# Rescheduling the preparation of the four Winograd activation combinations (h_diff, h_neg, x_low and their rounding) over the last nine halves of the first phase

A Trainium2 kernel in raw Bass, reviewed for correctness before it was run.

## The reference

~~~python
import math
import jax, jax.numpy as jnp
from jax import lax
import numpy as np
D_MODEL = 2048
BATCH = 1
SEQ = 512
DEPTH = 1
DEC_BATCH = 8
DEC_SEQ = 8
PAST_LEN = 4096
PAGE_SIZE = 128
CONV_DIM = D_MODEL
CONV_WIDTH = 3
GLA_HEADS = 4
GLA_DK_TOT = D_MODEL // 2
GLA_DV_TOT = D_MODEL
GLA_DK = GLA_DK_TOT // GLA_HEADS
GLA_DV = GLA_DV_TOT // GLA_HEADS
GLA_RANK = 16
GLA_TAU = 16.0
GLA_CHUNK = 64
NORM_EPS = 1e-6
SPLITS = (D_MODEL, D_MODEL, CONV_DIM, CONV_DIM, CONV_DIM, CONV_DIM,
          GLA_DK_TOT, GLA_DK_TOT, GLA_DV_TOT, GLA_DV_TOT, GLA_RANK)
IN_WIDTH = 2 * D_MODEL + 4 * CONV_DIM + 2 * GLA_DK_TOT + 2 * GLA_DV_TOT + GLA_RANK
kernel_name = "hybrid_shortconv_gla_step"
def rmsnorm(x, g):
    x32 = x.astype(jnp.float32)
    y = x32 * lax.rsqrt(jnp.mean(x32 * x32, axis=-1, keepdims=True) + NORM_EPS)
    return (y * g.astype(jnp.float32)).astype(x.dtype)
def gla_chunked(q, k, v, log_a, s0):
    B, L, H, K = q.shape
    V = v.shape[-1]
    c = math.gcd(L, GLA_CHUNK)
    n = L // c
    def blocks(t):
        return jnp.moveaxis(t.astype(jnp.float32).reshape(B, n, c, H, t.shape[-1]), 1, 0)
    mask = jnp.tril(jnp.ones((c, c), dtype=bool))[None, :, :, None, None]
    def step(S, inp):
        qc, kc, vc, ac = inp
        b = jnp.cumsum(ac, axis=1)
        diff = b[:, :, None] - b[:, None, :]
        decay = jnp.exp(jnp.where(mask, diff, -jnp.inf))
        scores = jnp.sum(qc[:, :, None] * kc[:, None, :] * decay, axis=-1)
        o_intra = jnp.einsum('btsh,bshv->bthv', scores, vc)
        o_inter = jnp.einsum('bthk,bhkv->bthv', qc * jnp.exp(b), S)
        b_last = b[:, -1]
        k_dec = kc * jnp.exp(b_last[:, None] - b)
        S_new = jnp.exp(b_last)[..., None] * S + jnp.einsum('bshk,bshv->bhkv', k_dec, vc)
        return S_new, o_intra + o_inter
    S_fin, o = lax.scan(step, s0.astype(jnp.float32), (blocks(q), blocks(k), blocks(v), blocks(log_a)))
    o = jnp.moveaxis(o, 0, 1).reshape(B, L, H, V)
    return o, S_fin
def mixer_layer(x, conv_buf, gla_state, norm_g, w_in, conv_w, w_alpha2, b_alpha,
                gla_norm_g, w_branch_a, w_branch_b, w_out):
    B, L, _ = x.shape
    h = rmsnorm(x, norm_g)
    proj = jnp.einsum('bld,dp->blp', h, w_in)
    idx = np.cumsum(SPLITS)[:-1].tolist()
    ga, gb, cB, cC, cx, cg, q, k, v, gg, lr = jnp.split(proj, idx, axis=-1)
    u = cC * cx
    u_pad = jnp.concatenate([conv_buf.astype(u.dtype), u], axis=1)
    conv = u_pad[:, 0:L] * conv_w[0]
    for j in range(1, CONV_WIDTH):
        conv = conv + u_pad[:, j:j + L] * conv_w[j]
    za = cB * conv * jax.nn.silu(cg)
    branch_a = jnp.einsum('blc,cd->bld', za, w_branch_a)
    new_buf = u_pad[:, L:]
    qh = q.reshape(B, L, GLA_HEADS, GLA_DK) * (GLA_DK ** -0.5)
    kh = k.reshape(B, L, GLA_HEADS, GLA_DK)
    vh = v.reshape(B, L, GLA_HEADS, GLA_DV)
    a_logit = (jnp.einsum('blr,rk->blk', lr, w_alpha2) + b_alpha).astype(jnp.float32)
    log_a = (jax.nn.log_sigmoid(a_logit) / GLA_TAU).reshape(B, L, GLA_HEADS, GLA_DK)
    o, S_new = gla_chunked(qh, kh, vh, log_a, gla_state)
    o = rmsnorm(o, gla_norm_g).astype(x.dtype)
    zb = o.reshape(B, L, GLA_DV_TOT) * jax.nn.silu(gg)
    branch_b = jnp.einsum('blv,vd->bld', zb, w_branch_b)
    merged = jax.nn.sigmoid(ga) * branch_a + jax.nn.sigmoid(gb) * branch_b
    x = x + jnp.einsum('bld,de->ble', merged, w_out)
    return x, new_buf, S_new
def setup_inputs(seed: int = 0) -> dict:
    key = jax.random.key(seed)
    ks = jax.random.split(key, 16)
    f32 = jnp.float32
    x_prompt = jax.random.normal(ks[0], (BATCH, SEQ, D_MODEL), f32)
    x_sample = jax.random.normal(ks[1], (DEC_BATCH, DEC_SEQ, D_MODEL), f32)
    state_conv = jax.random.normal(ks[2], (DEPTH, DEC_BATCH, CONV_WIDTH - 1, CONV_DIM), f32)
    state_gla = 0.5 * jax.random.normal(ks[3], (DEPTH, DEC_BATCH, GLA_HEADS, GLA_DK, GLA_DV), f32)
    norm_g = 1.0 + 0.02 * jax.random.normal(ks[4], (DEPTH, D_MODEL), f32)
    w_in = jax.random.normal(ks[5], (DEPTH, D_MODEL, IN_WIDTH), f32) * D_MODEL ** -0.5
    conv_w = jax.random.normal(ks[6], (DEPTH, CONV_WIDTH, CONV_DIM), f32) * CONV_WIDTH ** -0.5
    w_alpha2 = jax.random.normal(ks[7], (DEPTH, GLA_RANK, GLA_DK_TOT), f32) * GLA_RANK ** -0.5
    b_alpha = 0.01 * jax.random.normal(ks[8], (DEPTH, GLA_DK_TOT), f32)
    gla_norm_g = 1.0 + 0.02 * jax.random.normal(ks[9], (DEPTH, GLA_DV), f32)
    w_branch_a = jax.random.normal(ks[10], (DEPTH, CONV_DIM, D_MODEL), f32) * CONV_DIM ** -0.5
    w_branch_b = jax.random.normal(ks[11], (DEPTH, GLA_DV_TOT, D_MODEL), f32) * GLA_DV_TOT ** -0.5
    w_out = jax.random.normal(ks[12], (DEPTH, D_MODEL, D_MODEL), f32) * D_MODEL ** -0.5
    final_norm_g = 1.0 + 0.02 * jax.random.normal(ks[13], (D_MODEL,), f32)
    return {"x_prompt": x_prompt, "x_sample": x_sample, "state_conv": state_conv,
            "state_gla": state_gla, "norm_g": norm_g, "w_in": w_in, "conv_w": conv_w,
            "w_alpha2": w_alpha2, "b_alpha": b_alpha, "gla_norm_g": gla_norm_g,
            "w_branch_a": w_branch_a, "w_branch_b": w_branch_b, "w_out": w_out,
            "final_norm_g": final_norm_g}
def reference(x_prompt, x_sample, state_conv, state_gla, norm_g, w_in, conv_w, w_alpha2,
              b_alpha, gla_norm_g, w_branch_a, w_branch_b, w_out, final_norm_g):
    xp = x_prompt
    xs = x_sample
    Bp = x_prompt.shape[0]
    conv_p, gla_p, conv_s, gla_s = [], [], [], []
    for l in range(DEPTH):
        params = (norm_g[l], w_in[l], conv_w[l], w_alpha2[l], b_alpha[l], gla_norm_g[l],
                  w_branch_a[l], w_branch_b[l], w_out[l])
        buf0 = jnp.zeros((Bp, CONV_WIDTH - 1, CONV_DIM), xp.dtype)
        s0 = jnp.zeros((Bp, GLA_HEADS, GLA_DK, GLA_DV), jnp.float32)
        xp, bp, sp = mixer_layer(xp, buf0, s0, *params)
        xs, bs, ss = mixer_layer(xs, state_conv[l], state_gla[l], *params)
        conv_p.append(bp)
        gla_p.append(sp)
        conv_s.append(bs)
        gla_s.append(ss)
    y_prompt = rmsnorm(xp, final_norm_g)
    y_sample = rmsnorm(xs, final_norm_g)
    return (y_prompt, y_sample, jnp.stack(conv_p), jnp.stack(gla_p), jnp.stack(conv_s), jnp.stack(gla_s))
_drawn_inputs = setup_inputs
def setup_inputs(seed=0):
    import zlib
    import numpy as np
    out = dict(_drawn_inputs(seed))
    spreads = {}
    factors = {'b_alpha': 8.0, 'gla_norm_g': 8.0, 'final_norm_g': 2.773}
    for name, (base, spread) in spreads.items():
        noise = np.random.default_rng([zlib.crc32(name.encode()), seed]).standard_normal(out[name].shape)
        drawn = base * np.exp(spread * noise) if base else spread * noise
        out[name] = __import__('jax').numpy.asarray(drawn.astype(out[name].dtype))
    for name, factor in factors.items():
        out[name] = (out[name] * factor).astype(out[name].dtype)
    return out
~~~

## The kernel before

This version passed the check below.

Parts that the change does not touch are left out, as marked.

~~~python
from contextlib import ExitStack
import concourse.bass as bass
from concourse import mybir
ALU = mybir.AluOpType
ACT = mybir.ActivationFunctionType
AX_X = mybir.AxisListType.X
F32 = mybir.dt.float32
F32R = mybir.dt.float32r
U8 = mybir.dt.uint8
P = 128
EPS = 1e-6
TAU = 16.0
LEVELS = [64, 32, 16, 8, 4, 2, 1]
NLEVEL = len(LEVELS) + 1
STEPS = ["k"] * 2 + ["q"] * 2 + ["v"] * 4
NSTEP = len(STEPS)
NHALF = 2 * NSTEP
GATE_UNITS = 8
AT_LOGITS = 0
AT_KD = (7, 8, 9)
AT_LEVEL = (8, 9, 10, 11, 12, 13, 14, 15)
AT_V = (10, 12, 14, 16)
AT_SEQ = (18, 19, 20, 21, 22, 23, 24, 25)
AT_CHUNK = (17, 18, 19, 20, 26)
AT_MEAN = (18, 19, 20, 21, 27)
PRODUCTS = ("a11 b11", "s1 t1", "s2 t2", "a12 b21", "s3 t3", "s4 b22", "a22 t4")
NPROD = len(PRODUCTS)
STORED = ("b11", "t3", "b21", "b22", "t1", "t2", "t4")
RING = 3
SOURCE = ("a11", "a21", "a11", "a12", "a21", "a12", "a22")
SLOTS = (("y11", 0, 1, "y21", 2, "y22", 3),
         ("y12", "y11", 0, 1, "y21", 2, "y22"),
         (3, "y12", "y11", 0, 1, "y21", 2))
SPLIT_SLOT = (0, 4, 6, 8, 10, 11, 12)
FIRST = [(kind, m) for m in range(8) for kind in ("c", "x", "b", "g")]
FIRST += [("o", m) for m in range(8)]
FIRST += [("ga", m) for m in range(GATE_UNITS // 2, 8)] + [("gb", m) for m in range(8)]
PAIRS_G, PAIRS_B = len(FIRST), 8
U_X = 4 * 8
PAIR_A, PAIR_B = PAIRS_G, PAIRS_G + PAIRS_B
NPAIR = PAIRS_G + 2 * PAIRS_B
NG = NPAIR * NPROD
def hybrid_kernel(nc, x_prompt, x_sample, state_conv, state_gla, norm_g, w_in, conv_w, w_alpha2,
# ... lines 44 to 46 left out
    D = x_prompt.shape[2]
    TP = x_prompt.shape[1]
    NS, LS = x_sample.shape[0], x_sample.shape[1]
    TS = NS * LS
    T = TP + TS
    H, DK, DV = state_gla.shape[2:]
    RANK = w_alpha2.shape[1]
    KT = D // P
    NT = TP // P
    KK, VV = DK // P, DV // P
    CH = KT // H
    UNIT = KT * P
    LR_LO = 32
    G_S = TP // 2
    KH = KT // 2
    SCALED_BY_DVE, SCALED_BY_ACT = (0, 1, 2), (3, 4)
    HALF = T // 2
    LAST = T - P
    S0 = P - TS
    NB = NT + NS
# ... lines 67 to 80 left out
    zt_d = nc.dram_tensor("zt_d", [2, NPROD, P, KH, HALF], F32, kind="Internal").ap()
    o_d = nc.dram_tensor("o_d", [KT, P, T], F32, kind="Internal").ap()
    c_d = nc.dram_tensor("c_d", [P, KT * 2 * NS + 64], F32, kind="Internal").ap()
    gate_d = nc.dram_tensor("gate_d", [2, KT, P, T], F32, kind="Internal").ap()
    ma_d = nc.dram_tensor("ma_d", [KT, P, T], F32, kind="Internal").ap()
    mg_d = nc.dram_tensor("mg_d", [KT - KH - 2, P, T], F32, kind="Internal").ap()
    ctx = ExitStack()
    with ctx:
# ... lines 89 to 91 left out
        ctx.enter_context(nc.sbuf_tensor("arena", [P, arena_bytes // 4], F32))
# ... lines 93 to 106 left out
        HU = KH * P
# ... lines 108 to 141 left out
        act_x = put("act_x", [P, 4, 2, KH, HALF], F32R)
        x_f32 = nc.alloc_sbuf_tensor_at("x_f32", [P, 4, 2, KH, HALF], F32, offset=g_at)
        QUARTER = 2 * KH * HALF * 4
        arena_end = base + arena_bytes
# ... lines 146 to 193 left out
        acc = [ctx.enter_context(nc.psum_tensor(f"acc{n}", [P, 1024], F32)) for n in range(2)]
        bank = ctx.enter_context(nc.psum_tensor("bank", [P, 4, 512], F32))
# ... lines 196 to 200 left out
        NVEC = cgla + VV
        G4 = 4
        NXT = (NT + 1) * (KT // G4)
        S = {}
        def sem(name):
            S[name] = ctx.enter_context(nc.semaphore(name))
# ... lines 207 to 240 left out
        PER_BUF = {"a11": 2, "a22": 2, "a21": 1, "a12": 1}
        w_sum, part_hi, part_lo, prod_done = (sem(n) for n in ("w_sum", "part_hi", "part_lo", "prod_done"))
        x_raw, x_hi, x_lo = sem("x_raw"), sem("x_hi"), sem("x_lo")
        blk_in = [sem(f"blk_in{p}") for p in range(NPROD)]
        part_saved, c11_read, c12_read, c22_read, c21_act, c21_dve = (
# ... lines 246 to 257 left out
        START = 1
        block = ctx.enter_context(nc.Block())
        U_BODY = 1
        U_O = U_BODY + H * NSTEP + GATE_UNITS
        NH = 2 * (U_O - 1)
        NCH = NT + 1
# ... lines 264 to 272 left out
        def wait_turn(eng, s, value):
            eng.wait_ge(s, value)
            eng.sem_inc(passed, 1)
        def load_unit(sp, u, src, par):
            if not isinstance(u, int) or u >= 2:
# ... lines 278 to 290 left out
        def subtract_lo(dve, u, par):
            dve.wait_ge(hi_ready, u + 1)
            nc.vector.tensor_tensor(w_lo[par][:, :], raw[par][:, :], w_hi[par][:, :].bitcast(F32),
                                    ALU.subtract).then_inc(lo_ready, 1)
        PASSES = ((0, 0), (0, 1), (1, 0))
        def y_of(k, b, j):
# ... lines 297 to 311 left out
        def slot_of(slot, b, f32=False):
            if isinstance(slot, int):
                return (x_f32 if f32 else act_x)[:, slot, 1 - b, :, :]
            kh, j = int(slot[1]) - 1, int(slot[2]) - 1
            return (y_f32 if f32 else act_y)[:, kh * KH:(kh + 1) * KH, b, j * HALF:(j + 1) * HALF]
# ... lines 317 to 353 left out
        def _(sp):
# ... lines 355 to 390 left out
            for u in range(NPAIR):
# ... lines 392 to 400 left out
                elif u == 1:
                    sp.wait_ge(half_done, NH - 2)
                else:
                    sp.wait_ge(part_lo, NPROD * (u - 2) + 6)
# ... lines 405 to 414 left out
                if u == 0:
                    sp.wait_ge(half_done, NH - 2)
                else:
                    sp.wait_ge(part_lo, NPROD * (u - 1) + 5)
# ... lines 419 to 438 left out
        def _(pool):
# ... lines 440 to 468 left out
            pool.wait_ge(c_out, 32)
            for h in range(NH):
                i = head_at(h, 2)
                if i is not None and i + 1 < H:
# ... lines 473 to 497 left out
                if h % 2 == 0 and t >= 0:
                    pool.wait_ge(half_saved, h)
                    pool.dma_start(gate_d[0, t], mix_tile[:, 1, :]).then_inc(extra_out, 16)
            pool.wait_ge(half_saved, NH)
            pool.dma_start(gate_d[0, GATE_UNITS - 1], mix_tile[:, 1, :]).then_inc(extra_out, 16)
            pool.wait_ge(st_out[0], 16 * (NS // 2) * H)
# ... lines 504 to 533 left out
            def load_gate(f, t):
                pool.dma_start(gate_tile[:, t % 2, :], gate_d[f, t]).then_inc(gate_in[t % 2], 16)
            pool.wait_ge(half_done, NH)
            pool.wait_ge(x_lo, 3)
            pool.dma_start(state_c, c_d[:, 0:KT * 2 * NS]).then_inc(c_in, 16)
# ... lines 539 to 596 left out
        def queries(tokens, l):
            if l == len(LEVELS):
                return tokens
            B = LEVELS[l]
            return tokens.rearrange("p (c n) -> p c n", n=2 * B)[:, :, B:2 * B]
        def row_blocks(g):
            W = TS // 2
# ... lines 604 to 614 left out
        def _(act):
            A = nc.scalar.activation
# ... lines 617 to 736 left out
            def level_exp(i, l):
                act.wait_ge(lvl_diff, i * len(LEVELS) + l + 1)
                for half, sign in ((0, -1), (1, 1)):
                    B = LEVELS[l]
# ... lines 741 to 753 left out
                A(dec[:, :, :], dec[:, :, :], ACT.Exp, scale=-1.0).then_inc(act_self, 1)
                act.wait_ge(act_self, i + 1)
                A(dec[:, :, :], dec[:, :, :], ACT.Ln, bias=1.0).then_inc(soft_part, 1)
            def decays(i):
                act.wait_ge(cum_ready, i + 1)
                if i:
                    act.wait_ge(seq_upd, i * NS)
                    act.wait_ge(chunk_mm, (i - 1) * NCH + NT)
                A(decay_end[:, :, 0:NT], prompt_blocks(cum, P)[:, :, :, P - 1], ACT.Exp, scale=1 / TAU)
                A(decay_end[:, :, NT:NB], sample_blocks(cum, LS)[:, :, :, LS - 1], ACT.Exp, scale=1 / TAU)
                A(qe[:, :, :], cum[:, :, :], ACT.Exp, scale=1 / TAU).then_inc(eb_ready, 1)
            for h in range(NH):
                if h:
                    save_half(h - 1)
                i = head_at(h, AT_LOGITS + 1)
                if i is not None:
                    abs_logits(i)
                i, c = bit_at(h - 1, AT_MEAN)
                if i is not None:
                    root(h, i, c)
                i, c = bit_at(h - 1, AT_CHUNK[:NT])
                if i is not None:
                    chunk_outputs(i, c)
                i = head_at(h - 1, AT_SEQ[-1])
                if i is not None:
                    act.wait_ge(seq_mm, i * NS + NS)
                    A(q_state[:, :], b_smp, ACT.Copy).then_inc(inter_saved, 1)
                i, n = bit_at(h - 1, AT_KD)
                if i is not None:
                    save_kd(i, n)
                i, m = bit_at(h - 1, AT_V)
                if i is not None:
                    save_v(i, m)
                    if m == VV - 1:
                        seq_values(i)
                i, j = bit_at(h, AT_SEQ)
                if i is not None:
                    seq_round(i, j)
                i, l = bit_at(h, AT_LEVEL[:-1])
                if i is not None:
                    level_exp(i, l)
                i = head_at(h, AT_LOGITS + 1)
                if i is not None:
                    softplus(i)
                i = head_at(h, AT_KD[0] - 1)
                if i is not None:
                    act.wait_ge(kd_diff, i + 1)
                    A(mix_tile[:, :, :], mix_tile[:, :, :], ACT.Exp, scale=-1 / TAU).then_inc(kd_exp, 1)
                i = head_at(h, AT_V[0])
                if i is not None:
                    decays(i)
                if h % 2 == 0 and h + 2 < NH:
                    u = h // 2 + 2
                    round_hi(act, u, u % 2, u // 2 + 1)
                if h == NH - 2:
                    split_hi(0)
                if h - NH in (-5, -4, -2, -1):
                    q = {-5: 0, -4: 1, -2: 2, -1: 3}[h - NH]
                    act.wait_ge(x_raw, q + 1)
                    A(act_x[:, q, 1, :, :], x_f32[:, q, 0, :, :], ACT.Copy).then_inc(x_hi, 1)
            act.wait_ge(half_done, NH)
            split_hi(1)
            save_half(NH - 1)
            def save(u, b, dst, p):
                act.wait_ge(prod_done, NPROD * u + p + 1)
                A(dst[:, :], psum_of(u)[b], ACT.Copy).then_inc(part_saved, 1)
            def gate(u, n, j, c):
                dst = mix[u % 2][:, n, j * HALF:(j + 1) * HALF]
                if c is None:
                    act.wait_ge(prod_done, NPROD * u + NPROD)
                    A(dst, psum_of(u)[1], ACT.Sigmoid, scale=-1.0).then_inc(c21_act, 1)
                else:
                    act.wait_ge(c, u + 1)
                    A(dst, dst, ACT.Sigmoid, scale=-1.0 if n else 1.0).then_inc(act_self, 1)
            def sigmoid(u, k, n, src):
                z = closed_before(u)
                if k < 3:
                    act.wait_ge(added, 3 * z + k + 1)
                else:
                    act.wait_ge(prod_done, NPROD * u + NPROD)
                if 4 * z + k >= 2:
                    act.wait_ge(sig_read, 4 * z + k - 1)
                A(sig[:, k % 2, :], src, ACT.Sigmoid, scale=-1.0 if n else 1.0).then_inc(sig_set, 1)
            def save_tails(r):
                act.wait_ge(tail_turned, r + 1)
                if r:
                    act.wait_ge(tail_out, 16 * 8)
                for b in range(4):
                    ins = A(tail_rows[b], acc[1][0:2 * NS + 2, b * 2 * P:(b + 1) * 2 * P], ACT.Copy)
                ins.then_inc(tail_saved, 1)
            def merged_hi(t):
                if t < KT - 2:
                    act.wait_ge(mixed[t % 2], PAIRS_B + min(t // 2 + 1, PAIRS_B - 1))
                    if t >= KH:
                        act.wait_ge(mg_in, 16 * (KT - KH - 2))
                else:
                    act.wait_ge(mixed[t % 2], 2 * PAIRS_B)
                q = 2 * (t // KH)
                A(act_x[:, q:q + 2, 1, t % KH, :], merged_raw(t), ACT.Copy).then_inc(mix_hi, 1)
            for u in range(NPAIR):
                kind = FIRST[u][0] if u < PAIR_A else "branch"
                last = FIRST[u - 1][0] if 0 < u <= PAIR_A else "branch"
                for p in range(NPROD):
                    g = u * NPROD + p
                    if p == 1:
                        if u:
                            act.wait_ge(c11_read, u)
                        else:
                            act.wait_ge(o_ready, NCH * H)
                        save(u, 1, e1, 0)
                    if p == 2:
                        if u:
                            act.wait_ge(c22_read, u)
                        save(u, 2, e5, 1)
# ... lines 868 to 894 left out
                    for h, start in ((1, PAIR_A), (2, PAIR_B)):
                        if g - (start - 1) * NPROD in SPLIT_SLOT:
                            q = SPLIT_SLOT.index(g - (start - 1) * NPROD)
                            act.wait_ge(blk_in[q], 16 * h)
                            A(slot_of(SLOTS[h][q], 0), slot_of(SLOTS[h][q], 1, True), ACT.Copy).then_inc(x_hi, 1)
                    if g == NG - 2:
                        act.wait_ge(raw_in[1], 16 * (U_O // 2 + 1))
# ... lines 902 to 946 left out
        def _(pe):
# ... lines 948 to 958 left out
            WARM = (40, 10, 8, 5, 0)
# ... lines 960 to 1105 left out
            def mean(h, i, c):
# ... lines 1107 to 1109 left out
                nc.tensor.matmul(half_bank[h % 2][:, HALF:HALF + w], mean_w[:, :], ssq[:, 0:w], start=True, stop=True
                                 ).then_inc(mean_mm, 1)
            for h in range(NH):
                u, j = U_BODY + h // 2, h % 2
                par = u % 2
# ... lines 1115 to 1151 left out
            def turn_tails(r):
# ... lines 1153 to 1155 left out
                else:
                    pe.wait_ge(half_saved, NH)
                for q in range(KH):
                    t = r * 4 + q % 4 + q // 4 * KH
# ... lines 1160 to 1221 left out
        def _(dve):
            V = nc.vector
            for sm in (lo_ready, out_sum):
                dve.sem_inc(sm, START)
            V.memset(eps[:, :], EPS).then_inc(eps_set, 1)
            count = [0]
# ... lines 1228 to 1252 left out
                V.scalar_tensor_tensor(out=x_rows[0:n, t, :], in0=x_rows[0:n, t, :], scalar=stat[0:n, 24 + t:25 + t],
                                       in1=g_rows[0:n, :], op0=ALU.mult, op1=ALU.mult).then_inc(x_scaled, 1)
            scale_rows(0)
            for t in range(NT + 1):
                if t < NT:
                    scale_rows(t + 1)
                if t == 1:
                    dve.wait_ge(hi_ready, 1)
                    lr_w = w_hi[0][:, :].rearrange("p (k c) -> p k c", k=KT)
                    V.tensor_tensor(lr_w[:, :, LR_LO:LR_LO + RANK],
                                    raw[0][:, :].rearrange("p (k c) -> p k c", k=KT)[:, :, 0:RANK],
                                    lr_w[:, :, 0:RANK].bitcast(F32), ALU.subtract).then_inc(lo_ready, 1)
                n = P if t < NT else TS
                for g in range(KT // G4):
                    dve.wait_ge(h_hi, t * (KT // G4) + g + 1)
                    hk = act_y[:, g * G4:(g + 1) * G4, :, t * P:t * P + n]
                    V.tensor_tensor(hk[:, :, 1, :],
                                    acc[g // 2][:, g % 2 * 512:g % 2 * 512 + G4 * n].rearrange("p (k t) -> p k t", k=G4),
                                    hk[:, :, 0, :].bitcast(F32), ALU.subtract).then_inc(h_lo, 1)
            subtract_lo(dve, 1, 1)
            dve.wait_ge(const_in, 16 * 6)
            V.tensor_copy(masks[:, :, :].rearrange("p l t -> p (l t)"),
                          mix_tile[:, :, :].rearrange("p a t -> p (a t)")[:, 0:NLEVEL * P])
            dve.wait_ge(cst_t, 1)
            link(V.tensor_copy(cvec[:, 0:NVEC], bank[:, 1, 256:256 + NVEC]))
            V.tensor_scalar(cvec[:, NVEC:NVEC + VV], cvec[:, cgla:cgla + VV], -1.0, None, ALU.mult)
            V.tensor_copy(conv_state[:, :, :].rearrange("p k r -> p (k r)"), bank[:, 1, 0:KT * 2 * NS]
                          ).then_inc(cst_ready, 1)
            dve.wait_ge(lr_saved, 1)
            lr_p, lr_s = lr_t[:, 0:TP].rearrange("p (c t) -> p c t", c=NT), lr_t[:, TP:T]
            V.tensor_tensor(lr_p, lr_p, lr_parts(1)[0], ALU.add)
            V.tensor_tensor(lr_s, lr_s, lr_parts(1)[1], ALU.add).then_inc(lr_sum, 1)
            def split_lo(g):
                u, p = g // NPROD, g % NPROD
                dve.wait_ge(part_hi, g + 1)
                V.tensor_tensor(ring_lo[g % RING][:, :], piece_of[SOURCE[p]][u % 2][:, :],
                                ring_hi[g % RING][:, :].bitcast(F32), ALU.subtract).then_inc(part_lo, 1)
            def add_pieces(g):
                u, p = g // NPROD, g % NPROD
                a11, a21, a12, a22 = (piece_of[name][u % 2][:, :] for name in ("a11", "a21", "a12", "a22"))
                if p == 1:
                    dve.wait_ge(piece_in["a21"][0], 16 * (u + 1))
                    dve.wait_ge(piece_in["a22"][u % 2], 16 * (u // 2 + 1))
                    ins = V.tensor_tensor(a21, a21, a22, ALU.add)
                else:
                    dve.wait_ge(w_sum, sums_before(g) - 1)
                    dve.wait_ge(part_lo, u * NPROD + {2: 1, 4: 2, 5: 4}[p])
                if p == 2:
                    ins = V.tensor_tensor(a11, a11, a21, ALU.add)
                if p == 4:
                    ins = V.tensor_tensor(a21, a11, a22, ALU.subtract)
                if p == 5:
                    ins = V.tensor_tensor(a12, a12, a11, ALU.add)
                ins.then_inc(w_sum, 1)
            def h_of(kh, j, b):
                return act_y[:, kh * KH:(kh + 1) * KH, b, j * HALF:(j + 1) * HALF].bitcast(F32)
            def h_diff(q, a, b):
                low, high = x_f32[:, q, 0, :, :], x_f32[:, q, 1, :, :]
                V.tensor_tensor(high, h_of(*a, 0), h_of(*b, 0), ALU.subtract)
                link(V.tensor_tensor(low, h_of(*a, 1), h_of(*b, 1), ALU.subtract))
                link(V.tensor_tensor(low, low, high, ALU.add))
                dve.sem_inc(x_raw, 1)
            def h_neg(q, t, b):
                low = x_f32[:, q, 0, :, :]
                link(V.scalar_tensor_tensor(out=low, in0=x_f32[:, t, 0, :, :], scalar=-1.0, in1=h_of(*b, 0),
                                            op0=ALU.mult, op1=ALU.subtract))
                link(V.tensor_tensor(low, low, h_of(*b, 1), ALU.subtract))
                dve.sem_inc(x_raw, 1)
            def x_low(q):
                V.tensor_tensor(act_x[:, q, 0, :, :], x_f32[:, q, 0, :, :], act_x[:, q, 1, :, :].bitcast(F32),
                                ALU.subtract).then_inc(x_lo, 1)
            def level_diff(i, l):
                B = LEVELS[l]
                ins = None
                if l:
                    dve.wait_ge(gram_done, i * NLEVEL + l)
                for view, ok in ((prompt_blocks, True), (sample_blocks, 2 * B <= LS)):
                    if ok:
                        c = view(cum, 2 * B)
                        for kk in range(KK):
                            ref = c[:, kk, :, B - 1:B].to_broadcast(list(c[:, kk].shape))
                            ins = V.tensor_tensor(view(dec, 2 * B)[:, kk], c[:, kk], ref, ALU.subtract)
                ins.then_inc(lvl_diff, 1)
            def level_mult(i, l):
                B = LEVELS[l]
                tt = T if 2 * B <= LS else TP
                if l == 0:
                    dve.wait_ge(half_saved, NHALF * i + 8)
                dve.wait_ge(lvl_exp, i * len(LEVELS) + l + 1)
                for half, src in ((0, 1), (1, 0)):
                    for kk in range(KK):
                        a = dec[:, kk, 0:tt].rearrange("p (c n) -> p c n", n=2 * B)[:, :, half * B:(half + 1) * B]
                        b = qk[:, src, kk, 0:tt].rearrange("p (c n) -> p c n", n=2 * B)[:, :, half * B:(half + 1) * B]
                        ins = V.tensor_tensor(a, a, b, ALU.mult)
                ins.then_inc(lvl_ready, 1)
            def level_merge(i, l):
                if l == 0:
                    if i:
                        dve.wait_ge(chunk_mm, (i - 1) * NCH + NT)
                    link(V.memset(scores[:, 0:TP], 0.0))
                if l == 3:
                    if i:
                        dve.wait_ge(chunk_mm, i * NCH)
                    link(V.memset(scores[:, TP:T], 0.0))
                dve.wait_ge(gram_done, i * NLEVEL + l + 1)
                w = P if l == len(LEVELS) else P // 2
                for c in range(NT):
                    r = key_rows(l)
                    dst, m = queries(scores[0:r, c * P:(c + 1) * P], l), queries(masks[0:r, l, :], l)
                    src = b_gram[0:r, c * w:(c + 1) * w]
                    if w < P:
                        src = src.rearrange("p (c n) -> p c n", n=LEVELS[l])
                    ins = V.copy_predicated(dst, m, src)
                if l < len(LEVELS) and 2 * LEVELS[l] <= LS:
                    ins = V.copy_predicated(queries(scores[S0:P, TP:T], l), queries(masks[S0:P, l, S0:P], l),
                                            b_gram[S0:P, G_S:G_S + TS // 2].rearrange("p (c n) -> p c n", n=LEVELS[l]))
                if l == len(LEVELS) - 1:
                    link(ins)
                    ins = V.copy_predicated(scores[S0:P, TP:T], masks[S0:P, l + 1, S0:P],
                                            b_gram[S0:P, G_S + TS:G_S + 2 * TS])
                ins.then_inc(lvl_merged, 1)
            def sample_update(i, j):
                dve.wait_ge(seq_mm, i * NS + j + 1)
                for kk in range(KK):
# ... lines 1377 to 1380 left out
            def sample_split(i, j):
# ... lines 1382 to 1388 left out
                V.tensor_tensor(q_seq[:, :, TS + j * LS:TS + (j + 1) * LS], q_j,
                                q_seq[:, :, j * LS:(j + 1) * LS].bitcast(F32), ALU.subtract)
                dve.wait_ge(state_hi, i * NS + j + 1)
                V.tensor_tensor(s_lo[:, :, :], states[:, j % 2, :, :], s_hi[:, :, :].bitcast(F32),
                                ALU.subtract).then_inc(seq_split, 1)
                own, under, _, under_lo = row_blocks(j // (NS // 2))
                dve.wait_ge(kd_hi, i * NS + j + 1)
                for rows in (under, under_lo):
                    ins = V.scalar_tensor_tensor(out=kd_seq[rows, j % 2, :], in0=kd_rows[own, NT, :],
                                                 scalar=seq_sel[own, j:j + 1],
                                                 in1=kd_seq[own, j % 2, :].bitcast(F32),
                                                 op0=ALU.mult, op1=ALU.subtract)
                ins.then_inc(seq_kd, 1)
            def seq_values(i):
                dve.wait_ge(v2_hi, i + 1)
                for g in range(2):
                    own, _, by_lo, by_lo2 = row_blocks(g)
                    for rows in (by_lo, by_lo2):
                        ins = V.tensor_tensor(v2[rows, g, :], v_rows[own, NT, :], v2[own, g, :].bitcast(F32),
                                              ALU.subtract)
                ins.then_inc(v2_ready, 1)
            def chunk_update(i, c):
# ... lines 1411 to 1452 left out
            def log_decays(i):
                dve.wait_ge(neg_part, i + 1)
                dve.wait_ge(soft_part, i + 1)
                link(V.tensor_tensor(dec[:, :, :], cum[:, :, :], dec[:, :, :], ALU.subtract))
                if i == 0:
                    dve.wait_ge(reset_in, 16)
                for kk in range(KK):
                    ins = V.tensor_tensor_scan(cum[:, kk, :], reset[:, :], dec[:, kk, :], 0.0, ALU.mult, ALU.add)
                ins.then_inc(cum_ready, 1)
            def decayed_keys(i):
                dve.wait_ge(cum_ready, i + 1)
                dve.wait_ge(v_turned, VV * i)
                for view, w in ((prompt_blocks, P), (sample_blocks, LS)):
                    for kk in range(KK):
                        c = view(cum, w)[:, kk]
                        ins = V.tensor_tensor(view(mix_tile, w)[:, kk], c, c[:, :, w - 1:w].to_broadcast(list(c.shape)),
                                              ALU.subtract)
                ins.then_inc(kd_diff, 1)
                dve.wait_ge(kd_exp, i + 1)
                dve.wait_ge(half_saved, NHALF * i + 4)
                V.tensor_tensor(mix_tile[:, :, :], mix_tile[:, :, :], qk[:, 1, :, :], ALU.mult).then_inc(kd_ready, 1)
            for h in range(NH):
                i, l = bit_at(h, AT_LEVEL[:-1])
                if i is not None:
                    level_diff(i, l)
                i = head_at(h, AT_LOGITS + 1)
                if i is not None:
                    neg_logits(i)
                ij = bit_at(h - 1, AT_SEQ)
                if ij[0] is not None:
                    sample_update(*ij)
                ic = bit_at(h - 1, AT_CHUNK[:NT])
                if ic[0] is not None:
                    chunk_update(*ic)
                ic = bit_at(h - 1, AT_MEAN)
                if ic[0] is not None:
                    normalise(h, *ic)
                il = bit_at(h - 1, AT_LEVEL)
                if il[0] is not None:
                    level_merge(*il)
                i = head_at(h - 1, AT_V[-1])
                if i is not None:
                    seq_values(i)
                ij = bit_at(h, AT_SEQ)
                if ij[0] is not None:
                    sample_split(*ij)
                i, l = bit_at(h, AT_LEVEL[:-1])
                if i is not None:
                    level_mult(i, l)
                i = head_at(h, AT_LOGITS + 1)
                if i is not None:
                    log_decays(i)
                i = head_at(h, AT_KD[0] - 1)
                if i is not None:
                    decayed_keys(i)
                i = head_at(h, AT_V[0])
                if i is not None:
                    dve.wait_ge(eb_ready, i + 1)
                    V.tensor_tensor(qe[:, :, :], qe[:, :, :], qk[:, 0, :, :], ALU.mult).then_inc(qe_ready, 1)
                ic = bit_at(h - 1, AT_CHUNK)
                if ic[0] is not None:
                    sum_squares(*ic)
                if h % 2 == 0 and h + 2 < NH:
                    subtract_lo(dve, h // 2 + 2, h // 2 % 2)
                if h == NH - 6:
                    h_diff(0, (0, 0), (0, 1))
                if h == NH - 5:
                    dve.wait_ge(seq_mm, NS * H)
                    dve.wait_ge(sp_out, 16 * H)
                    h_neg(1, 0, (1, 1))
                    dve.wait_ge(x_hi, 1)
                    x_low(0)
                if h == NH - 3:
                    for r in range(2):
                        dve.wait_ge(st_out[r], 16 * (NS // 2) * H)
                    dve.wait_ge(o_ready, NCH * H)
                    h_diff(2, (1, 1), (0, 1))
                if h == NH - 2:
                    split_lo(0)
                    add_pieces(1)
                    add_pieces(2)
                    dve.wait_ge(o_out[0], 16 * 3 * H)
                    dve.wait_ge(o_out[1], 16 * 2 * H)
                    h_neg(3, 1, (1, 0))
                    dve.wait_ge(x_hi, 2)
                    x_low(1)
                if h == NH - 1:
                    dve.wait_ge(x_hi, 3)
                    x_low(2)
            split_lo(1)
            def quarter(tile, n, j):
                return tile[:, n, j * HALF:(j + 1) * HALF]
            def merged_of(t):
                if t < KH:
                    return merged_raw(t)
                return mix_tile[:, t % 2, :].rearrange("p (h t) -> p h t", h=2)
            def parts_ready(u, p):
                dve.wait_ge(part_saved, 4 * u + {3: 1, 4: 4, 5: 3, 6: 4}[p])
                if p != 4:
                    dve.wait_ge(prod_done, NPROD * u + p + 1)
            def terms(u, p):
                b1, b2, b3 = psum_of(u)
                return {3: (0, 0, b1, e1[:, :], c11_read), 4: (1, 1, v_3[:, :], e5[:, :], c22_read),
                        5: (0, 1, b3, v_2[:, :], c12_read)}[p]
            def gates(u, p):
                if p == 6:
                    return
                n, j, a, b, read = terms(u, p)
                if p == 3:
                    before = gates_before(u, u % 2)
                    if before:
                        dve.wait_ge(gate_out[u % 2], 16 * before)
                    else:
                        dve.wait_ge(z_out, 48 * (2 * KH - u % 2))
                parts_ready(u, p)
                V.tensor_tensor(quarter(mix[u % 2], n, j), a, b, ALU.add).then_inc(read, 1)
            def conv_c(u, p):
                if p == 6:
                    return
                n, j, a, b, read = terms(u, p)
                parts_ready(u, p)
                V.tensor_tensor(c_tile[n][:, j, :], a, b, ALU.add).then_inc(read, 1)
            def samples(t):
                return t.rearrange("p (s l) -> p s l", s=NS)
            def conv_x(u, p):
                parts_ready(u, p)
                if p == 6:
                    dve.wait_ge(c21_act, sum(by_act[:u]))
                    V.tensor_tensor(u_row[:, 1, 2:HALF + 2], c_tile[1][:, 0, :], psum_of(u)[1], ALU.mult
                                    ).then_inc(c21_dve, 1)
                    return
                if u == 1 and p == 3:
                    dve.wait_ge(extra_out, 16 * GATE_UNITS)
                n, j, a, b, read = terms(u, p)
                t = b if p != 4 else a
                link(V.tensor_tensor(t, a, b, ALU.add))
                c = c_tile[n][:, j, :]
                if j == 0:
                    V.tensor_tensor(u_row[:, n, 2:HALF + 2], c, t, ALU.mult).then_inc(read, 1)
                else:
                    w = TP - HALF
                    V.tensor_tensor(u_row[:, n, HALF + 2:TP + 2], c[:, 0:w], t[:, 0:w], ALU.mult)
                    V.tensor_tensor(u_smp[:, n, :, 2:], samples(c[:, w:]), samples(t[:, w:]), ALU.mult).then_inc(read, 1)
            def conv_y(u, n, prompt):
# ... lines 1597 to 1654 left out
            def close_sums(u):
# ... lines 1656 to 1660 left out
                dve.wait_ge(c21_dve, c21_done(u)[1])
                link(V.tensor_tensor(t1, b11, b12, ALU.subtract))
                V.tensor_tensor(b12, b22, b12, ALU.subtract)
                link(V.scalar_tensor_tensor(out=t2, in0=b22, scalar=-1.0, in1=t1, op0=ALU.mult, op1=ALU.subtract))
                V.scalar_tensor_tensor(out=sum_4, in0=t2, scalar=-1.0, in1=b21, op0=ALU.mult, op1=ALU.subtract
                                       ).then_inc(z_ready, 1)
            def branch_a(u, p):
# ... lines 1668 to 1732 left out
            def merged_lo(t):
                dve.wait_ge(mix_hi, t + 1)
                q = 2 * (t // KH)
                V.tensor_tensor(act_x[:, q:q + 2, 0, t % KH, :], merged_raw(t),
                                act_x[:, q:q + 2, 1, t % KH, :].bitcast(F32), ALU.subtract).then_inc(mix_lo, 1)
            first = {"c": conv_c, "x": conv_x, "b": conv_b, "g": close_add, "o": close_add, "ga": gates, "gb": gates}
            dve.wait_ge(half_saved, NH)
            V.memset(u_row[:, :, 0:2], 0.0)
            dve.wait_ge(c_in, 32)
            for u in range(NPAIR):
                kind = FIRST[u][0] if u < PAIR_A else "branch"
                last = FIRST[u - 1][0] if 0 < u <= PAIR_A else "branch"
                for p in range(NPROD):
# ... lines 1746 to 1753 left out
                    if g == 0:
                        dve.wait_ge(x_hi, 4)
                        x_low(3)
                    if kind == "b" and p == 0:
                        conv_tails(u)
# ... lines 1759 to 1772 left out
                    for h, start in ((1, PAIR_A), (2, PAIR_B)):
                        if g - (start - 1) * NPROD in SPLIT_SLOT:
                            q = SPLIT_SLOT.index(g - (start - 1) * NPROD)
                            slot = SLOTS[h][q]
                            dve.wait_ge(x_hi, 4 + NPROD * (h - 1) + q + 1)
                            V.tensor_tensor(slot_of(slot, 1), slot_of(slot, 1, True), slot_of(slot, 0).bitcast(F32),
                                            ALU.subtract).then_inc(x_lo, 1)
            dve.wait_ge(prod_done, NG - 1)
            subtract_lo(dve, U_O, U_O % 2)
# ... lines 1782 to 1820 left out
            refined(stat[:, 16:16 + NT + 1], stat[:, 8:8 + NT + 1], None, stat[:, 24:24 + NT + 1],
                    stat[:, 32:32 + NT + 1])
            dve.sem_inc(y_rstd, 1)
            dve.wait_ge(weighted, KT)
            for t in SCALED_BY_DVE:
                V.tensor_scalar(resid[:, t, :], resid[:, t, :], stat[:, 24 + t:25 + t], None, ALU.mult
                                ).then_inc(y_dve, 1)
_INS = ["x_prompt", "x_sample", "state_conv", "state_gla", "norm_g", "w_in", "conv_w", "w_alpha2", "b_alpha",
# ... lines 1829 to 1843 left out
def kernel(**inputs):
# ... lines 1845 to 1850 left out
    for name in _INS:
        a = _np.ascontiguousarray(inputs[name])
        arrays[f"in_{name}"] = a
        args.append(nc.dram_tensor(f"in_{name}", a.shape, _mybir.dt.from_np(a.dtype), kind="ExternalInput").ap())
# ... lines 1855 to 1858 left out
    args.append(nc.dram_tensor("in_const_f32", a.shape, _mybir.dt.float32, kind="ExternalInput").ap())
# ... lines 1860 to 1862 left out
    for n, shape in enumerate(outs):
        args.append(nc.dram_tensor(f"out_{n}", shape, _mybir.dt.float32, kind="ExternalOutput").ap())
# ... lines 1865 to 1868 left out
~~~

## The change

The four activation combinations needed by the first Winograd products were built in a few heavy bursts on the Vector engine near the end of the projection halves. The change cuts `h_diff` and `h_neg` into single-instruction steps and spreads them over halves NH-9 to NH-1. Slots 0 and 1 are built and rounded by the Scalar engine earlier, and slot 1 is given its low part earlier. This leaves less Vector and Scalar work in the final halves, so the tensor engine should reach the product phase with less waiting.

~~~diff
--- before.py
+++ after.py
@@ -806,10 +806,10 @@
                     u = h // 2 + 2
                     round_hi(act, u, u % 2, u // 2 + 1)
                 if h == NH - 2:
                     split_hi(0)
-                if h - NH in (-5, -4, -2, -1):
-                    q = {-5: 0, -4: 1, -2: 2, -1: 3}[h - NH]
+                if h - NH in (-6, -5, -2, -1):
+                    q = {-6: 0, -5: 1, -2: 2, -1: 3}[h - NH]
                     act.wait_ge(x_raw, q + 1)
                     A(act_x[:, q, 1, :, :], x_f32[:, q, 0, :, :], ACT.Copy).then_inc(x_hi, 1)
             act.wait_ge(half_done, NH)
             split_hi(1)
@@ -1305,20 +1305,25 @@
                     ins = V.tensor_tensor(a12, a12, a11, ALU.add)
                 ins.then_inc(w_sum, 1)
             def h_of(kh, j, b):
                 return act_y[:, kh * KH:(kh + 1) * KH, b, j * HALF:(j + 1) * HALF].bitcast(F32)
-            def h_diff(q, a, b):
+            def h_diff(q, a, b, step):
                 low, high = x_f32[:, q, 0, :, :], x_f32[:, q, 1, :, :]
-                V.tensor_tensor(high, h_of(*a, 0), h_of(*b, 0), ALU.subtract)
-                link(V.tensor_tensor(low, h_of(*a, 1), h_of(*b, 1), ALU.subtract))
-                link(V.tensor_tensor(low, low, high, ALU.add))
-                dve.sem_inc(x_raw, 1)
-            def h_neg(q, t, b):
+                if step == 0:
+                    link(V.tensor_tensor(low, h_of(*a, 1), h_of(*b, 1), ALU.subtract))
+                if step == 1:
+                    link(V.tensor_tensor(high, h_of(*a, 0), h_of(*b, 0), ALU.subtract))
+                if step == 2:
+                    link(V.tensor_tensor(low, low, high, ALU.add))
+                    dve.sem_inc(x_raw, 1)
+            def h_neg(q, t, b, step):
                 low = x_f32[:, q, 0, :, :]
-                link(V.scalar_tensor_tensor(out=low, in0=x_f32[:, t, 0, :, :], scalar=-1.0, in1=h_of(*b, 0),
-                                            op0=ALU.mult, op1=ALU.subtract))
-                link(V.tensor_tensor(low, low, h_of(*b, 1), ALU.subtract))
-                dve.sem_inc(x_raw, 1)
+                if step == 0:
+                    link(V.scalar_tensor_tensor(out=low, in0=x_f32[:, t, 0, :, :], scalar=-1.0, in1=h_of(*b, 0),
+                                                op0=ALU.mult, op1=ALU.subtract))
+                if step == 1:
+                    link(V.tensor_tensor(low, low, h_of(*b, 1), ALU.subtract))
+                    dve.sem_inc(x_raw, 1)
             def x_low(q):
                 V.tensor_tensor(act_x[:, q, 0, :, :], x_f32[:, q, 0, :, :], act_x[:, q, 1, :, :].bitcast(F32),
                                 ALU.subtract).then_inc(x_lo, 1)
             def level_diff(i, l):
@@ -1513,31 +1518,36 @@
                 if ic[0] is not None:
                     sum_squares(*ic)
                 if h % 2 == 0 and h + 2 < NH:
                     subtract_lo(dve, h // 2 + 2, h // 2 % 2)
+                if h - NH in (-9, -8, -7):
+                    h_diff(0, (0, 0), (0, 1), h - NH + 9)
                 if h == NH - 6:
-                    h_diff(0, (0, 0), (0, 1))
-                if h == NH - 5:
                     dve.wait_ge(seq_mm, NS * H)
                     dve.wait_ge(sp_out, 16 * H)
-                    h_neg(1, 0, (1, 1))
+                    h_neg(1, 0, (1, 1), 0)
+                    h_neg(1, 0, (1, 1), 1)
+                if h == NH - 5:
                     dve.wait_ge(x_hi, 1)
                     x_low(0)
+                if h == NH - 4:
+                    dve.wait_ge(x_hi, 2)
+                    x_low(1)
                 if h == NH - 3:
                     for r in range(2):
                         dve.wait_ge(st_out[r], 16 * (NS // 2) * H)
                     dve.wait_ge(o_ready, NCH * H)
-                    h_diff(2, (1, 1), (0, 1))
+                    for step in range(3):
+                        h_diff(2, (1, 1), (0, 1), step)
                 if h == NH - 2:
                     split_lo(0)
                     add_pieces(1)
                     add_pieces(2)
                     dve.wait_ge(o_out[0], 16 * 3 * H)
                     dve.wait_ge(o_out[1], 16 * 2 * H)
-                    h_neg(3, 1, (1, 0))
-                    dve.wait_ge(x_hi, 2)
-                    x_low(1)
+                    h_neg(3, 1, (1, 0), 0)
                 if h == NH - 1:
+                    h_neg(3, 1, (1, 0), 1)
                     dve.wait_ge(x_hi, 3)
                     x_low(2)
             split_lo(1)
             def quarter(tile, n, j):
~~~

## The check

The check is the build for the chip, then a run in the instruction-level simulator with its race detector on. The run must end, and the outputs must be finite and agree with the reference within bounds. The ways it can end:

A. it passes
B. a data race: two accesses to the same memory (SBUF, PSUM or DRAM) that nothing orders, a PSUM bank conflict among them
C. a semaphore race: a wait that different increments can meet, or an increment or clear that is not ordered with a wait and can change what the wait sees
D. deadlock or hang: instructions wait on each other for ever, whether the build finds the cycle, the simulator stops, or the run times out
E. NaN or inf turns up in an output or on the way
F. wrong values: finite, but they differ from the reference by more than the check allows
G. a read of memory that was never written or still holds another tile's data, or an access out of bounds
H. the build refuses the kernel: no space, an operand or instruction that the hardware rules do not allow, or a check of the builder such as low-precision accumulation
I. the chip stops the program with an error

## The review, before the run

With H=4, NSTEP=8 and GATE_UNITS=8, U_O is 41 and NH is 80. The edited halves are 71 to 79. T=576, HALF=288, KH=8.

**Layout of a slot.** `x_f32` is placed by `alloc_sbuf_tensor_at(..., offset=g_at)` with the shape of `act_x`. Each tensor is 72 KiB per partition, and `act_y`, which the steps read through `h_of`, is another 72 KiB. Separate storage for all three would be 216 KiB, which leaves no room for weights and pieces. The code also treats `x_f32` as an overlay: raw values sit at index 0, the rounded part goes to index 1, and the low part replaces the raw at index 0. So `x_low(q)`, which writes `act_x[:, q, 0, :, :]`, destroys `x_f32[:, q, 0, :, :]`.

**Readers of a raw slot.** The raw value of slot 0 is read by ACT's rounding, `h_neg(1, 0, ...)` and `x_low(0)`. In the new order `h_neg(1)` runs at 74 and `x_low(0)` at 75, which is safe.

The raw value of slot 1 is read by ACT's rounding, `x_low(1)` and `h_neg(3, 1, (1, 0), 0)`, whose `in0` is `x_f32[:, 1, 0, :, :]`. The old code ran `h_neg(3, 1, ...)` and then `x_low(1)`, both at NH-2. The new code runs `x_low(1)` at NH-4 (76) and the reading step at NH-2 (78). The reader therefore sees raw minus rounded, a residue near zero.

**Size of the error.** The intended values are:
- slot 0 = h11-h12
- slot 1 = -(h11-h12)-h22
- slot 3 = -slot1-h21 = h11-h12+h22-h21

After the change, slot 3 is about -h21. Three terms of order one are missing. Slot 3 is t4, used by `a22 t4` at p == 6 in all first-group pairs through `SLOTS[0]`. With 1024 contracted terms and weights of std 2048^-0.5, the error in C21 has std about sqrt(3·0.5) ≈ 1.2, on projections of about unit size. It hits the second unit of every pair over the first 288 prompt tokens, so `y_prompt` is plainly wrong and finite.

**Is it reported as a race first?** Both instructions are on DVE. Between them, `h_diff(2, ...)` at 77 runs three `link` calls. The old `h_diff` left `high` unlinked and relied on the next `link` to cover it. By the same reasoning the write at 76 is complete and ordered before the read at 78. The order is well defined and simply the wrong one.

**Semaphore counts.**
- `x_raw` reaches 1, 2, 3, 4 at DVE 73, 74, 77, 79. ACT waits for these at 74, 75, 78, 79.
- `x_hi` 1, 2, 3 come at ACT 74, 75, 78. DVE waits at 75, 76, 79.
- At 79, `h_neg` step 1 raises `x_raw` before DVE waits on `x_hi`, so there is no cycle.
- `x_lo` still counts slots 0, 1, 2, 3 in order, so waits on it keep their meaning.

**Rounding over `high`.** ACT writes `act_x[:, 0, 1]` over `high` only after step 2 is linked and `x_raw` is raised. Safe.

**Earlier reuse of the arena.** Slot 0 is now written at 71 to 73 with no wait, while `sample_split(3, 5..7)` and the sequence matmuls still run. Slot 1 moves from 75 to 74, ahead of `sum_squares(3, 4)`. It keeps its waits on `seq_mm` and `sp_out`, and `sample_update(3, 7)` already waits for `seq_mm` 32. The overlay map is not among the lines shown, so a conflict here cannot be excluded. The explicit waits place the prompt state and sequence operands in slot 1 and the sample states in slot 2, which suggests slot 0 holds buffers that die near half 64.

**Numerics of `h_diff`.** Low is formed before high, but the sum is the same.

**Least trusted place.** `x_low(1)` at `h == NH - 4`, before `h_neg(3, 1, (1, 0), 0)`.

Chances: A 3%, B 13%, C 1%, D 3%, E 1%, F 76%, G 2%, H 1%, I 0%.

Forecast: F

## The result

The version read memory that it had not written, or went out of bounds.

~~~text
RuntimeError: Attempt to read data for sbuf tensor x_f32_87 (id: 45) accessed memory that's potentially conflicting with
  - act_x_86 (line 96, 
~~~

## The repair

A later version passed the same check. Against the failing version:

~~~diff
--- before.py
+++ after.py
@@ -1524,35 +1524,36 @@
                 if h == NH - 6:
                     dve.wait_ge(seq_mm, NS * H)
                     dve.wait_ge(sp_out, 16 * H)
                     h_neg(1, 0, (1, 1), 0)
                     h_neg(1, 0, (1, 1), 1)
                 if h == NH - 5:
                     dve.wait_ge(x_hi, 1)
                     x_low(0)
                 if h == NH - 4:
-                    dve.wait_ge(x_hi, 2)
-                    x_low(1)
-                if h == NH - 3:
                     for r in range(2):
                         dve.wait_ge(st_out[r], 16 * (NS // 2) * H)
                     dve.wait_ge(o_ready, NCH * H)
-                    for step in range(3):
-                        h_diff(2, (1, 1), (0, 1), step)
+                    h_diff(2, (1, 1), (0, 1), 0)
+                    h_diff(2, (1, 1), (0, 1), 1)
+                if h == NH - 3:
+                    h_diff(2, (1, 1), (0, 1), 2)
+                    dve.wait_ge(o_out[0], 16 * 3 * H)
+                    dve.wait_ge(o_out[1], 16 * 2 * H)
+                    h_neg(3, 1, (1, 0), 0)
                 if h == NH - 2:
                     split_lo(0)
                     add_pieces(1)
                     add_pieces(2)
-                    dve.wait_ge(o_out[0], 16 * 3 * H)
-                    dve.wait_ge(o_out[1], 16 * 2 * H)
-                    h_neg(3, 1, (1, 0), 0)
+                    dve.wait_ge(x_hi, 2)
+                    x_low(1)
+                    h_neg(3, 1, (1, 0), 1)
                 if h == NH - 1:
-                    h_neg(3, 1, (1, 0), 1)
                     dve.wait_ge(x_hi, 3)
                     x_low(2)
             split_lo(1)
             def quarter(tile, n, j):
                 return tile[:, n, j * HALF:(j + 1) * HALF]
             def merged_of(t):
                 if t < KH:
                     return merged_raw(t)
                 return mix_tile[:, t % 2, :].rearrange("p (h t) -> p h t", h=2)
~~~

## Which parts matter

Each of these was run through the same check:

- only the part of the repair at lines 1533 to 1535 (from `dve.wait_ge(x_hi, 2)`) of the failing version: deadlocked ("DeadlockException: Deadlock detected! / simulate(): machine quiescent with 40 timeline(s) still parked — deadlock: /   core 0 I-10577: parked on DeviceAcquire { device: Engine { engine: PE, component: WAIT_STAGE }, role: OTHER, parts: DeviceParts { mask: 65535, mode: 0 } }")
- only the part of the repair at lines 1539 to 1540 (from `for step in range(3):`) of the failing version: read memory that it had not written, or went out of bounds, as before
- only the part of the repair at lines 1545 to 1549 (from `dve.wait_ge(o_out[0], 16 * 3 * H)`) of the failing version: read memory that it had not written, or went out of bounds, as before
- the repair without its part at lines 1533 to 1535 (from `dve.wait_ge(x_hi, 2)`) of the failing version: read memory that it had not written, or went out of bounds, as before
- the repair without its part at lines 1539 to 1540 (from `for step in range(3):`) of the failing version: read memory that it had not written, or went out of bounds, as before
- the repair without its part at lines 1545 to 1549 (from `dve.wait_ge(o_out[0], 16 * 3 * H)`) of the failing version: deadlocked ("DeadlockException: Deadlock detected! / simulate(): machine quiescent with 40 timeline(s) still parked — deadlock: /   core 0 I-10577: parked on DeviceAcquire { device: Engine { engine: PE, component: WAIT_STAGE }, role: OTHER, parts: DeviceParts { mask: 65535, mode: 0 } }")

## Why

**The fault.** It is these lines of the failing version, placed too early:

`if h == NH - 4:` / `dve.wait_ge(x_hi, 2)` / `x_low(1)`

`x_f32` and `act_x` are two names for the same storage, as the message confirms. `x_low(1)` reads `x_f32[:, 1, 0, :, :]` and writes its result through the other name, to `act_x[:, 1, 0, :, :]`. From then on the raw value of slot 1 is gone and its bytes belong to `act_x`.

One reader of that raw value was still to come. At `h == NH - 2` the code runs `h_neg(3, 1, (1, 0), 0)`, whose first operand is `in0=x_f32[:, t, 0, :, :]` with `t` equal to 1. NH is 80, so the write is in half 76 and the read in half 78, both on the Vector engine. In the earlier version both stood under `h == NH - 2`, with `h_neg(3, 1, (1, 0))` before `x_low(1)`.

The simulator refuses a read of bytes that another tensor now holds: "Attempt to read data for sbuf tensor x_f32_87 ... accessed memory that's potentially conflicting with - act_x_86". The run therefore stops before any output is compared. As far as it is printed, the message names the tensors and not the instruction; the repair runs tie it to this pair.

**What removes it.** The repair takes `x_low(1)` out of NH-4, puts `h_neg(3, 1, (1, 0), 0)` at NH-3 and puts `dve.wait_ge(x_hi, 2)` / `x_low(1)` at NH-2. The read now precedes the overwrite, so this is a cure and does not merely silence the check.

The runs of parts agree, once each is read as a program:

- Lines 1533 to 1535 alone remove `x_low(1)` and never put it back. The repair without lines 1545 to 1549 does the same. Both deadlock with PE parked on the same I-10577. Before its pair loop DVE then raises `x_lo` twice, with `x_low(0)` and `x_low(2)`, where the passing version raises it three times.
- The printed lines then give a cycle. Pool stops at `pool.wait_ge(x_lo, 3)`, which stands before its DMA into `state_c` that raises `c_in`. DVE stops at `dve.wait_ge(c_in, 32)` before the pair loop, and its next `x_lo` increment, `x_low(3)` at `g == 0`, is inside that loop. Any other lines that raise `c_in`, and PE's own waits, are left out, so it is inferred that PE at I-10577 is held by this cycle.
- Lines 1539 to 1540 alone keep `x_low(1)` at NH-4, so both calls of `h_neg` step 0 for slot 3, now at NH-3 and NH-2, still read too late.
- Lines 1545 to 1549 alone call `x_low(1)` twice, and the second call reads `x_f32[:, 1, 0]` after the first overwrote it. They also lose step 0 of `h_neg(3, ...)`.
- The repair without 1533 to 1535 leaves `x_low(1)` at NH-4, ahead of step 0 at NH-3.
- The repair without 1539 to 1540 orders `x_low(1)` well, but never runs step 0 for slot 3, so step 1 reads a `low` that step 0 never filled. This is the same verdict, probably from a different read.

So no single part is enough, partly because the removal and the new placement of each call fall in different parts.

**What has no part in it.** Moving `h_diff(2, ...)` to NH-4 and NH-3 is scheduling. The earlier halves in which slots 0 and 1 are built, the step split and the changed ACT halves all stay in the version that passed. A smaller repair would keep the rest and place `dve.wait_ge(x_hi, 2)` and `x_low(1)` after `h_neg(3, 1, (1, 0), 0)` at NH-2 (not run).

## On a chip

By the code it would do harm: the bytes of slot 1 would hold raw minus rounded, so slot 3 would come out near -h21 and the products that use it would be wrong but finite, with no error to announce it. Nothing shown suggests that the chip checks which tensor name a read goes through, and this was not run on a chip.

## The review in hindsight

The review found the fault and its place exactly: "The new code runs `x_low(1)` at NH-4 (76)", and as its least trusted place "`x_low(1)` at `h == NH - 4`, before `h_neg(3, 1, (1, 0), 0)`". It chose another letter.

What went wrong is the conclusion drawn from "The order is well defined and simply the wrong one". That sentence holds, but the review took it to mean that the run would reach the comparison of values, and gave G 2%. It asked whether a race would be reported before the comparison, but not whether the read itself would be refused. The review had already written that `x_f32` is an overlay of `act_x` and that `x_low(q)` writes `act_x[:, q, 0, :, :]`. The reader names `x_f32`. A read through one tensor of bytes last written through another is what case G describes as memory that "still holds another tile's data", and that could be seen from `x_low` and `h_neg` once the overlay was known.

Its estimate of the numerical damage describes what would follow if the read were allowed; no run shows it. Nothing in the runs speaks against its semaphore counts. It could not exclude a conflict from building slots 0 and 1 earlier; the repaired version keeps those moves and passes.

## What to carry to other kernels

When steps that work in place are rescheduled, list every reader of each raw value, including later steps that build another slot from it, and keep the overwrite behind the last one. Where the overwrite goes through a second tensor name on the same bytes, a late Vector read through the first name, ordered behind the overwrite as here, is refused by the simulator before any value is compared, so expect that verdict rather than wrong values. When moving a call that raises a semaphore, make sure that it is still called exactly once: both runs here that lost `x_low(1)` deadlocked.
